# Moving the layer-0 weight spill out of the matmul sequence into a paced side generator with its own staging tile

A Trainium2 kernel in Tile, reviewed for correctness before it was run.

## The reference

~~~python
import math
import jax, jax.numpy as jnp
from jax import lax
import numpy as np
D_MODEL = 1024
BATCH = 1
SEQ = 1024
DEPTH = 2
CHUNK = 64
N_MIXERS = 2
MLA_HEADS = 8
MLA_Q_LORA = 512
MLA_KV_LORA = 256
MLA_NOPE = 128
MLA_ROPE = 64
MLA_V = 128
ROPE_THETA = 10000.0
Q_BLOCK = 128
ML_HEADS = 4
ML_DV = D_MODEL // ML_HEADS
ML_DK = ML_DV // 2
D_FF = 2816
CONV_W = 3
EPS = 1e-6
N_MLA_LAYERS = (DEPTH + N_MIXERS - 1) // N_MIXERS
N_ML_LAYERS = DEPTH // N_MIXERS
kernel_name = "hybrid_mla_mlstm_convffn_adaln"
def rms_norm(x, gain=None):
    x32 = x.astype(jnp.float32)
    y = x32 * lax.rsqrt(jnp.mean(x32 * x32, axis=-1, keepdims=True) + EPS)
    if gain is not None:
        y = y * gain.astype(jnp.float32)
    return y.astype(x.dtype)
def rope_tables(positions):
    inv_freq = 1.0 / (ROPE_THETA ** (jnp.arange(0, MLA_ROPE, 2, dtype=jnp.float32) / MLA_ROPE))
    ang = positions.astype(jnp.float32)[..., None] * inv_freq
    return jnp.cos(ang), jnp.sin(ang)
def apply_rope(t, cos, sin):
    t32 = t.astype(jnp.float32)
    t1, t2 = jnp.split(t32, 2, axis=-1)
    out = jnp.concatenate([t1 * cos - t2 * sin, t1 * sin + t2 * cos], axis=-1)
    return out.astype(t.dtype)
def mla_mixer(h, cos, sin, w_in, q_norm, w_q_up, kv_norm, w_kv_up, w_out):
    B, S, _ = h.shape
    proj = h @ w_in
    cq, ckv, k_rope = jnp.split(proj, [MLA_Q_LORA, MLA_Q_LORA + MLA_KV_LORA], axis=-1)
    q = (rms_norm(cq, q_norm) @ w_q_up).reshape(B, S, MLA_HEADS, MLA_NOPE + MLA_ROPE)
    q_nope = q[..., :MLA_NOPE]
    q_rope = apply_rope(q[..., MLA_NOPE:], cos[:, :, None, :], sin[:, :, None, :])
    k_rope = apply_rope(k_rope, cos, sin)
    kv = (rms_norm(ckv, kv_norm) @ w_kv_up).reshape(B, S, MLA_HEADS, MLA_NOPE + MLA_V)
    k_nope, v = kv[..., :MLA_NOPE], kv[..., MLA_NOPE:]
    scale = (MLA_NOPE + MLA_ROPE) ** -0.5
    n_blk = S // Q_BLOCK
    k_chunk = jnp.arange(S) // CHUNK
    def to_blocks(t):
        return t.reshape(B, n_blk, Q_BLOCK, *t.shape[2:]).swapaxes(0, 1)
    def attend(args):
        qn, qr, blk = args
        s = (jnp.einsum('bqhd,bkhd->bhqk', qn, k_nope)
             + jnp.einsum('bqhr,bkr->bhqk', qr, k_rope)).astype(jnp.float32) * scale
        q_chunk = (blk * Q_BLOCK + jnp.arange(Q_BLOCK)) // CHUNK
        allowed = k_chunk[None, :] <= q_chunk[:, None]
        s = jnp.where(allowed, s, -jnp.inf)
        p = jax.nn.softmax(s, axis=-1).astype(v.dtype)
        return jnp.einsum('bhqk,bkhd->bqhd', p, v)
    o = lax.map(attend, (to_blocks(q_nope), to_blocks(q_rope), jnp.arange(n_blk)))
    o = o.swapaxes(0, 1).reshape(B, S, MLA_HEADS * MLA_V)
    return o @ w_out
def mlstm_mixer(h, w_in, b_gates, head_norm, w_out):
    B, S, _ = h.shape
    NC = S // CHUNK
    H = ML_HEADS
    qk_w, v_w = H * ML_DK, H * ML_DV
    proj = h @ w_in
    q, k, v, o, gates = jnp.split(proj, [qk_w, 2 * qk_w, 2 * qk_w + v_w, 2 * qk_w + 2 * v_w], axis=-1)
    gates = gates.astype(jnp.float32) + b_gates.astype(jnp.float32)
    i_pre, f_pre = gates[..., :H], gates[..., H:]
    log_f = jax.nn.log_sigmoid(f_pre)
    def to_chunks(t, d):
        return t.astype(jnp.float32).reshape(B, NC, CHUNK, H, d).transpose(1, 0, 3, 2, 4)
    def gate_chunks(t):
        return t.reshape(B, NC, CHUNK, H).transpose(1, 0, 3, 2)
    qc = to_chunks(q, ML_DK)
    kc = to_chunks(k, ML_DK) * (ML_DK ** -0.5)
    vc = to_chunks(v, ML_DV)
    ic = gate_chunks(i_pre)
    bc = lax.cumsum(gate_chunks(log_f), axis=3)
    causal = jnp.tril(jnp.ones((CHUNK, CHUNK), dtype=bool))
    def step(carry, inp):
        C, n, m = carry
        qt, kt, vt, it, bt = inp
        dmat = jnp.where(causal, bt[..., :, None] - bt[..., None, :] + it[..., None, :], -jnp.inf)
        inter_log = bt + m[..., None]
        m_t = jnp.maximum(inter_log, jnp.max(dmat, axis=-1))
        inter_w = jnp.exp(inter_log - m_t)
        s_mat = jnp.einsum('bhtd,bhsd->bhts', qt, kt) * jnp.exp(dmat - m_t[..., None])
        num = (inter_w[..., None] * jnp.einsum('bhvd,bhtd->bhtv', C, qt)
               + jnp.einsum('bhts,bhsv->bhtv', s_mat, vt))
        den = inter_w * jnp.einsum('bhd,bhtd->bht', n, qt) + jnp.sum(s_mat, axis=-1)
        h_out = num / jnp.maximum(jnp.abs(den), jnp.exp(-m_t))[..., None]
        b_last = bt[..., -1]
        w_log = b_last[..., None] - bt + it
        m_new = jnp.maximum(b_last + m, jnp.max(w_log, axis=-1))
        decay = jnp.exp(b_last + m - m_new)
        ws = jnp.exp(w_log - m_new[..., None])
        C_new = decay[..., None, None] * C + jnp.einsum('bhs,bhsv,bhsd->bhvd', ws, vt, kt)
        n_new = decay[..., None] * n + jnp.einsum('bhs,bhsd->bhd', ws, kt)
        return (C_new, n_new, m_new), h_out
    init = (jnp.zeros((B, H, ML_DV, ML_DK), jnp.float32),
            jnp.zeros((B, H, ML_DK), jnp.float32),
            jnp.zeros((B, H), jnp.float32))
    _, hc = lax.scan(step, init, (qc, kc, vc, ic, bc))
    hs = hc.transpose(1, 0, 3, 2, 4).reshape(B, S, H, ML_DV)
    hs = hs * lax.rsqrt(jnp.mean(hs * hs, axis=-1, keepdims=True) + EPS)
    hs = hs * head_norm.astype(jnp.float32).reshape(H, ML_DV)
    y = hs.reshape(B, S, v_w) * jax.nn.sigmoid(o.astype(jnp.float32))
    return y.astype(h.dtype) @ w_out
def conv_ffn(h, w_up, conv_w, conv_b, w_down):
    a, g = jnp.split(h @ w_up, 2, axis=-1)
    a = lax.conv_general_dilated(a, conv_w[:, None, :], window_strides=(1,),
                                 padding=[(CONV_W - 1, 0)],
                                 dimension_numbers=('NWC', 'WIO', 'NWC'),
                                 feature_group_count=D_FF) + conv_b
    return (jax.nn.gelu(a, approximate=False) * g) @ w_down
def setup_inputs(seed: int = 0) -> dict:
    key = jax.random.key(seed)
    ks = iter(jax.random.split(key, 32))
    D = D_MODEL
    def nrm(shape, fan_in, mult=1.0):
        return jax.random.normal(next(ks), shape, jnp.float32) * (mult * fan_in ** -0.5)
    def gain(shape):
        return 1.0 + 0.02 * jax.random.normal(next(ks), shape, jnp.float32)
    x = jax.random.normal(next(ks), (BATCH, SEQ, D), jnp.float32)
    c = jax.random.normal(next(ks), (BATCH, D), jnp.float32)
    offset = jax.random.randint(next(ks), (BATCH,), 0, 4096, dtype=jnp.int32)
    positions = offset[:, None] + jnp.arange(SEQ, dtype=jnp.int32)[None, :]
    mod_w = nrm((DEPTH, D, 6 * D), D, 0.5)
    mod_b = 0.02 * jax.random.normal(next(ks), (DEPTH, 6 * D), jnp.float32)
    NA = N_MLA_LAYERS
    mla_w_in = nrm((NA, D, MLA_Q_LORA + MLA_KV_LORA + MLA_ROPE), D)
    mla_q_norm = gain((NA, MLA_Q_LORA))
    mla_w_q_up = nrm((NA, MLA_Q_LORA, MLA_HEADS * (MLA_NOPE + MLA_ROPE)), MLA_Q_LORA)
    mla_kv_norm = gain((NA, MLA_KV_LORA))
    mla_w_kv_up = nrm((NA, MLA_KV_LORA, MLA_HEADS * (MLA_NOPE + MLA_V)), MLA_KV_LORA)
    mla_w_out = nrm((NA, MLA_HEADS * MLA_V, D), MLA_HEADS * MLA_V)
    NB = N_ML_LAYERS
    ml_w_in = nrm((NB, D, 2 * ML_HEADS * ML_DK + 2 * ML_HEADS * ML_DV + 2 * ML_HEADS), D)
    i_bias = 0.1 * jax.random.normal(next(ks), (NB, ML_HEADS), jnp.float32)
    f_bias = (jnp.linspace(3.0, 6.0, ML_HEADS, dtype=jnp.float32)[None, :]
              + 0.1 * jax.random.normal(next(ks), (NB, ML_HEADS), jnp.float32))
    ml_b_gates = jnp.concatenate([i_bias, f_bias], axis=-1)
    ml_head_norm = gain((NB, ML_HEADS * ML_DV))
    ml_w_out = nrm((NB, ML_HEADS * ML_DV, D), ML_HEADS * ML_DV)
    ffn_w_up = nrm((DEPTH, D, 2 * D_FF), D)
    ffn_conv_w = nrm((DEPTH, CONV_W, D_FF), CONV_W)
    ffn_conv_b = 0.02 * jax.random.normal(next(ks), (DEPTH, D_FF), jnp.float32)
    ffn_w_down = nrm((DEPTH, D_FF, D), D_FF)
    final_norm = gain((D,))
    return {"x": x, "c": c, "positions": positions,
            "mod_w": mod_w, "mod_b": mod_b,
            "mla_w_in": mla_w_in, "mla_q_norm": mla_q_norm, "mla_w_q_up": mla_w_q_up,
            "mla_kv_norm": mla_kv_norm, "mla_w_kv_up": mla_w_kv_up, "mla_w_out": mla_w_out,
            "ml_w_in": ml_w_in, "ml_b_gates": ml_b_gates, "ml_head_norm": ml_head_norm,
            "ml_w_out": ml_w_out,
            "ffn_w_up": ffn_w_up, "ffn_conv_w": ffn_conv_w, "ffn_conv_b": ffn_conv_b,
            "ffn_w_down": ffn_w_down, "final_norm": final_norm}
def reference(x, c, positions, mod_w, mod_b,
              mla_w_in, mla_q_norm, mla_w_q_up, mla_kv_norm, mla_w_kv_up, mla_w_out,
              ml_w_in, ml_b_gates, ml_head_norm, ml_w_out,
              ffn_w_up, ffn_conv_w, ffn_conv_b, ffn_w_down, final_norm):
    cos, sin = rope_tables(positions)
    c_act = jax.nn.silu(c)
    for i in range(DEPTH):
        mod = c_act @ mod_w[i] + mod_b[i]
        sh_a, sc_a, g_a, sh_f, sc_f, g_f = [t[:, None, :] for t in jnp.split(mod, 6, axis=-1)]
        h = rms_norm(x) * (1 + sc_a) + sh_a
        j = i // N_MIXERS
        if i % N_MIXERS == 0:
            y = mla_mixer(h, cos, sin, mla_w_in[j], mla_q_norm[j], mla_w_q_up[j],
                          mla_kv_norm[j], mla_w_kv_up[j], mla_w_out[j])
        else:
            y = mlstm_mixer(h, ml_w_in[j], ml_b_gates[j], ml_head_norm[j], ml_w_out[j])
        x = x + g_a * y
        h = rms_norm(x) * (1 + sc_f) + sh_f
        x = x + g_f * conv_ffn(h, ffn_w_up[i], ffn_conv_w[i], ffn_conv_b[i], ffn_w_down[i])
    return rms_norm(x, final_norm)
_drawn_inputs = setup_inputs
def setup_inputs(seed=0):
    import zlib
    import numpy as np
    out = dict(_drawn_inputs(seed))
    spreads = {}
    factors = {'mla_q_norm': 8.0,
     'mla_kv_norm': 8.0,
     'ml_head_norm': 47.937,
     'ffn_conv_b': 21.526,
     'final_norm': 8.943}
    for name, (base, spread) in spreads.items():
        noise = np.random.default_rng([zlib.crc32(name.encode()), seed]).standard_normal(out[name].shape)
        drawn = base * np.exp(spread * noise) if base else spread * noise
        out[name] = __import__('jax').numpy.asarray(drawn.astype(out[name].dtype))
    for name, factor in factors.items():
        out[name] = (out[name] * factor).astype(out[name].dtype)
    return out
~~~

## The kernel before

This version passed the check below.

Parts that the change does not touch are left out, as marked.

~~~python
import math
from contextlib import ExitStack
import numpy as np
import concourse.bass as bass
import concourse.tile as tile
from concourse import mybir
from concourse.masks import make_identity
from concourse._compat import with_exitstack
F32 = mybir.dt.float32
F32R = mybir.dt.float32r
I32 = mybir.dt.int32
AF = mybir.ActivationFunctionType
ALU = mybir.AluOpType
AX = mybir.AxisListType
P = 128
D = 1024
S = 1024
KT = D // P
WIN = 832
HS = 512
NH = 8
MH = 4
NC = 8
FT = 22
EPS = 1e-6
QSCALE = (128 + 64) ** -0.5
KSCALE = 128 ** -0.5
NEG = -3.0e38
AFTER_SSQ = 6
EVAC = (7, 9)
INNER = 5
EARLY = 2
DVA = 258
QK1 = 5
SCALE_ACT = ((0, 0), (1, 0), (1, 1))
STEPS = "nspppnspppoooonmooso", "nnsposppooponpmspoopo"
XW = (4, 2)
WARM = 14
W0, W0_RSTD, WF, WF_RSTD = (6, 10), (4, 8), (4, 5), (4, 4)
SHARE = 7
GATES = (2, 20, 24, 28)
MODS = (0,) * 4 + (2,) * 11 + (3,)
BS = 3
K_SSQ, K_ROWS, K_ROPE, K_NORM = 2, 4, 3, 3
ROWS_A = ((),) * 6 + ((0, 1, 2, 3), (4, 5))
ROWS_B = ((6, 7), (), (8, 9, 10, 11), (12, 13, 14), (), (), (), ())
K_SHIFT = 0
AFTER_RSTD = 3
AHEAD, LOOK, RAWS, MRAWS = 4, (7, 5), 5, 2
X_WAIT, X_RSTD = (12, 3), (8, 3)
TURN = 2
XB = (2, 0)
HB = ((4, 3), (1, 5))
_W = [("mb0", 48), ("mb1", 48), ("qn", 4), ("kvn", 2), ("hn", 8), ("fn", 8), ("invf", 1), ("mg", 3), ("gb", 2),
      ("cw0", 66), ("cb0", 22), ("cw1", 66), ("cb1", 22)]
COL = {}
# ... lines 57 to 60 left out
NCOL = _o
COLS = ((0, COL["cw0"]), (COL["cw0"], COL["cw1"]), (COL["cw1"], NCOL))
INVF = [
# ... lines 64 to 72 left out
PAIRS = tuple((U_MQ + i, U_MK + i) for i in range(4)) + ((U_MO, U_MO + 1),)
OG = 2
TWO_PI = 2.0 * math.pi
# ... lines 76 to 78 left out
MAGIC = 1.5 * 2.0 ** 23
PI_IN = 3.1415925
@with_exitstack
def trunk_kernel(ctx: ExitStack, tc: tile.TileContext, xT, pos, c_d, cols_d, mod_w, win, winT, w0, w1, wf, wd, out):
    nc = tc.nc
    PSUM = bass.MemoryType.PSUM
# ... lines 85 to 89 left out
    cst = ctx.enter_context(tc.tile_pool(name="cst", bufs=1))
    blk = ctx.enter_context(tc.tile_pool(name="blk", bufs=1))
    dram = ctx.enter_context(tc.tile_pool(name="dram", bufs=1, space=bass.MemoryType.DRAM))
    psA = ctx.enter_context(tc.tile_pool(name="psA", bufs=4, space=PSUM))
    def phase(name, **kw):
        st = ExitStack()
        p = st.enter_context(tc.tile_pool(name=name, bufs=1, reuse_waits="tile", **kw))
        return st, p
    wst, wp, wbufs, wraws = None, None, 3, 2
    ctx.callback(lambda: wst and wst.close())
    def open_weights(bufs, raws):
        nonlocal wst, wp, wbufs, wraws
        if wst is not None:
# ... lines 103 to 105 left out
    def block(i, shape, dt, name):
        return blk.tile(shape, dt, tag=f"b{i}", name=nm(name))
    crow = cst.tile([P, D], F32, name="crow")
    nc.sync.dma_start(crow, c_d.broadcast_to([P, D]))
    act.activation(crow, crow, AF.Silu)
    cols = [cst.tile([P, COLS[0][1]], F32, name="cols"), None, None]
    ident = cst.tile([P, P], F32, name="ident")
    make_identity(nc, ident)
    ones = cst.tile([P, 1], F32, name="ones")
    pool.memset(ones, 1.0)
    nhalf = cst.tile([P, 4], F32, name="nhalf")
    pool.memset(nhalf, -0.5)
    modc = [cst.tile([P, 48], F32, name=f"modc{i}") for i in range(2)]
# ... lines 119 to 123 left out
    def load_cols(i, p):
        a, b = COLS[i]
        if i > 0:
            cols[i] = p.tile([P, b - a], F32, name=f"cols{i}")
        nc.sync.dma_start(cols[i], cols_d[:, a:b])
    def mm_tile(name):
        return psA.tile([P, HS], F32, tag="mm", name=nm(name))
    def unit(src, w=1024):
        raw = wp.tile([P, 1024], F32, tag="wraw", bufs=wraws, name=nm("wraw"))[:, 0:w]
        nc.sync.dma_start(raw, src)
        hi = wp.tile([P, 1024], F32R, tag="whi", bufs=wbufs, name=nm("whi"))[:, 0:w]
        lo = wp.tile([P, 1024], F32R, tag="wlo", bufs=wbufs, name=nm("wlo"))[:, 0:w]
        act.activation(hi, raw, AF.Copy)
        dve.tensor_tensor(lo, raw, hi.bitcast(F32), ALU.subtract)
        return hi, lo
    def mm3(ps, ls, rs, first, last, more=False):
        lh, ll = ls
        rh, rl = rs
# ... lines 142 to 145 left out
    def turns():
        for e in list(queue):
            e[0] -= 1
            if e[0] == 0:
                queue.remove(e)
                e[1]()
    def mm2(ps, u, rs, first, last):
        rh, rl = rs
        both = lambda: pe.matmul(ps, u, rh, start=first, stop=last)
# ... lines 155 to 181 left out
    class Squares:
        def __init__(self, p, w=HS, share=False, bufs=2, eng=None, pin=False, sqs=2):
            tile_ = lambda tag, n, size=HS: p.tile([P, size], F32, tag=f"{tag}{size}", bufs=n, name=nm(tag))[:, 0:w]
# ... lines 185 to 202 left out
    def rstd_cols(ssq, n, ps=None):
# ... lines 204 to 209 left out
        var = cst.tile([P, 4], F32, tag="var", bufs=2, name=nm("var"))
        rstd = cst.tile([P, 4], F32, tag="rstd", bufs=2, name=nm("rstd"))
# ... lines 212 to 220 left out
    def rstd_later(ssq, n, key, then, wait=None, ps=None, turn=AFTER_RSTD):
        def cols_():
            rstd = rstd_cols(ssq, n, ps)
            later(turn, lambda: then(to_rows(rstd, ssq.w, ps)), key)
        later(wait or AFTER_SSQ, cols_, key)
    def norm_k(p, x, rb, l, j, k, hhi, hlo):
        sh = modc[l][:, j * 8 + k:j * 8 + k + 1]
        sc = modc[l][:, (j + 1) * 8 + k:(j + 1) * 8 + k + 1]
        t = p.tile([P, 1024], F32, tag="raw", bufs=RAWS, name=nm("nt"))[:, 0:HS]
# ... lines 230 to 248 left out
    def tab_tile(i, dt, name):
        return pt.tile([P, S], dt, tag=f"t{i}", name=nm(name))
# ... lines 251 to 253 left out
    psS = stS.enter_context(tc.tile_pool(name="psS", bufs=1, space=PSUM, reuse_waits="tile"))
# ... lines 255 to 258 left out
    us = [[(p0w if k < INNER else p0).tile([P, w], F32R, name=f"win{j}{k}") for j, w in (("h", 896), ("l", 768))]
# ... lines 260 to 262 left out
    def small(name):
        return psS.tile([P, HS], F32, tag="sm", bufs=1, name=nm(name))
# ... lines 265 to 292 left out
    def in_acc():
        return [mm_tile("ia") for _ in range(4)] + [psS.tile([P, HS], F32, tag="ia", bufs=3, name=nm("ia"))
                                                    for _ in range(3)]
    def rope_tables(scr):
        Q = S // 4
# ... lines 298 to 315 left out
        cs_d = dram.tile([3, 4, 32, Q], F32, name="csd")
# ... lines 317 to 325 left out
    def x_rows(hf):
        def keep_rb(rb):
            rbs[hf] = p0.tile([P, HS], F32, tag="rbs", bufs=2, name=nm("rbs"))
# ... lines 329 to 341 left out
    rows, shrow, inb = [], None, cst.tile([P, 7], F32, name="inb")
    def load_row():
        r = len(rows)
        if r < KT + 7:
            i = r % 6
            rows.append(tab_tile(i, F32, "row") if i < 4 else p0.tile([P, D], F32, tag=f"row{i}", name=nm("row")))
# ... lines 348 to 489 left out
    psB = stB.enter_context(tc.tile_pool(name="psB", bufs=1, space=PSUM, reuse_waits="tile"))
    o_d = [[dram.tile([P, HS], F32, name=f"od{hf}_{i}") for i in range(NH)] for hf in range(2)]
# ... lines 492 to 540 left out
    qrs = [pa.tile([P, S], F32R, name=f"qr{i}") for i in range(3)]
    def scores(q, kk, qr, hf):
        p = p_a[:, 0:4 * HS].rearrange("p (i s) -> p i s", i=4) if hf == 0 else block(1, [P, 4, S], F32, "p")
        for i in range(4):
            qs, qrs_ = slice(i * P, (i + 1) * P), slice(hf * HS + i * P, hf * HS + (i + 1) * P)
            L = (hf * 4 + i + 1) * P
            ps = psB.tile([P, 1024], F32, tag="sc", bufs=2, name=nm("sc"))
# ... lines 548 to 558 left out
            nmx = pa.tile([P, 1], F32, tag="nmx", bufs=4, name=nm("nmx"))
            sm = pa.tile([P, 1], F32, tag="sm", bufs=4, name=nm("sm"))
# ... lines 561 to 564 left out
            rs = pa.tile([P, 1], F32, tag="rs", bufs=4, name=nm("rs"))
# ... lines 566 to 571 left out
    def attend(p, v, i, hf, head):
        nk = hf * 4 + 4
        def turn(kt):
# ... lines 575 to 578 left out
            ph = pa.tile([P, HS], F32R, tag="ph", bufs=TURN + 1, name=nm("ph"))
            pl = pa.tile([P, HS], F32R, tag="pl", bufs=TURN + 1, name=nm("pl"))
# ... lines 581 to 597 left out
        ot = pa.tile([P, HS], F32, tag="ot", bufs=1, name=nm("ot"))
# ... lines 599 to 640 left out
    def projections():
        for g in range(NH // 2):
# ... lines 643 to 648 left out
            def k_of(i, hf):
                if hf == 0:
                    kks[i] = [pa.tile([P, S], F32R, tag=f"k{j}", bufs=2, name=nm("k")) for j in range(2)]
                proj_k(kks[i], part(kvu, i * 256, 256), hf)
            def q_of(i, hf):
                q = qs[i, hf] = [pa.tile([P, HS], F32R, tag=f"q{j}", bufs=2, name=nm("q")) for j in range(2)]
                proj_q(q, part(qnu, i * 512, 512), hf)
            for i in range(2):
                for hf in range(2):
# ... lines 658 to 664 left out
                    yield qs[i, hf], kks[i], qr[i], kvu, i, hf, g * 2 + i
    def piece(gen, n=1):
        for _ in range(n):
            next(gen, None)
# ... lines 669 to 719 left out
    def open_ffn(i):
# ... lines 721 to 723 left out
        psC = stP.enter_context(tc.tile_pool(name="psC", bufs=1, space=PSUM, reuse_waits="tile"))
# ... lines 725 to 727 left out
    def out_proj(px, psC, osrc, us, w, l, early=0):
        def up_ps(name):
            return psC.tile([P, HS], F32, tag="up", bufs=4, name=nm(name))
# ... lines 731 to 733 left out
        for hf in range(2):
# ... lines 735 to 737 left out
            for m in range(KT):
# ... lines 739 to 744 left out
                store_x(2 * l, hf, m, x)
                ssq.keep(x[:, m, :]) if hf and m == KT - 1 else ssq.add(x[:, m, :])
            if hf == 0:
                hh, hl = h_tiles(0)
# ... lines 749 to 751 left out
        for n, i in (("T1", 1), ("B22", 6), ("T2", 5), ("T3", 7)):
            t = (px if i > 5 else blk).tile([P, KT, HS], F32R, tag=f"b{i}", name=nm(n))
# ... lines 754 to 764 left out
    def two(t, k):
        return t[:, k:k + 2, :]
    def split_two(t, k, src):
        act.activation(two(t[0], k), src, AF.Copy)
        dve.tensor_tensor(two(t[1], k), src, two(t[0], k).bitcast(F32), ALU.subtract)
    def split_t(t, j, src, eng):
        act.activation(t[0][:, j, :], src, AF.Copy)
        eng.tensor_tensor(t[1][:, j, :], src, t[0][:, j, :].bitcast(F32), ALU.subtract)
    def operands_first(x, rb, l, hh, hl, j=3):
        for k in range(0, KT, 2):
# ... lines 775 to 778 left out
    def operands_second(px, xs, rb, l, T, j=3, kept=None, t4_home=0):
        x1, x2 = xs
        for k in range(0, KT, 2):
            by_rows(x2, k, rb)
            for i in (k, k + 1):
                h_of(x2, i, l, x2[:, i, :], j)
                if kept and i < 4:
                    nc.sync.dma_start(kept[i], x2[:, i, :])
        low = (0, 2)
# ... lines 788 to 792 left out
        def rest():
            yield
            for k in low:
                dve.tensor_tensor(two(x1, k), two(x2, k + 4), two(x1, k), ALU.subtract)
                split_two(T["T2"], k, two(x1, k))
            yield
            for k in low:
                dve.tensor_tensor(two(x2, k), two(x2, k + 4), two(x2, k), ALU.subtract)
                split_two(T["T3"], k, two(x2, k))
            yield
            t4 = home(px, t4_home, F32R, "T4")
            T["T4"] = t4[:, 0:4], t4[:, 4:8]
            for k in low:
# ... lines 806 to 809 left out
    def home(px, i, dt, name):
        return (px if i > 5 else blk).tile([P, KT, HS], dt, tag=f"b{i}", name=nm(name))
    def mlp(px, psC, T, l, u_d, pd, done, cols, extra=None, scaled=None, store=None, more=None, spill=None, homes=(6, 0), first=None):
# ... lines 813 to 815 left out
        def raw(m, i):
            t = px.tile([P, 1024], F32, tag="raw", bufs=RAWS, name=nm("raw"))
            nc.sync.dma_start(t, wf[l, m, i])
            return t
        room = []
        def wop(src, eng):
            if not room:
                t = [wp.tile([P, 1024], F32R, tag=f"w{j}", bufs=wbufs, name=nm(f"w{j}")) for j in ("hi", "lo")]
                room.extend([x[:, i * HS:(i + 1) * HS] for x in t] for i in range(2))
            hi, lo = [v[:, 0:src.shape[-1]] for v in room.pop(0)]
            act.activation(hi, src, AF.Copy)
            eng.tensor_tensor(lo, src, hi.bitcast(F32), ALU.subtract)
            return hi, lo
        def weights_of(raw, room_for=None):
            def w_a(g):
                g["ra"] = raw(g["m"], 0)
                return wop(g["ra"][:, 0:HS], dve)
            def w_s1(g):
                g["rg"] = raw(g["m"], 1)
                t = room_for() if room_for else wp.tile([P, 1024], F32, tag="wraw", bufs=wraws, name=nm("wsum"))
                g["s"], g["t"] = t[:, 0:HS], t[:, HS:]
                dve.tensor_tensor(g["s"], g["rg"][:, 0:HS], g["rg"][:, HS:], ALU.add)
                return wop(g["s"], dve)
            def w_s4(g):
                if g["again"]:
                    g["ra"] = raw(g["m"], 0)
                dve.tensor_tensor(g["s"], g["s"], g["ra"][:, 0:HS], ALU.subtract)
                dve.tensor_tensor(g["t"], g["ra"][:, HS:], g["s"], ALU.subtract)
                return wop(g["t"], dve)
            def w_s3(g):
                dve.tensor_tensor(g["t"], g["ra"][:, 0:HS], g["rg"][:, 0:HS], ALU.subtract)
                return wop(g["t"], dve)
            def w_g2(g):
                if "rg" not in g:
                    g["rg"] = raw(g["m"], 1)
                return wop(g["rg"][:, HS:], dve)
            return {1: w_a, 2: lambda g: wop(g["ra"][:, HS:], dve), 3: w_s4, 4: w_g2,
                    5: w_s1, 6: lambda g: wop(g["s"], dve), 7: w_s3}
        def prod(ps, w, t, first, T=T):
            need(T["B11" if t in ("B11", "B21") else "T1"])
            for j in range(4):
                mm3(ps, wk(w, j), (T[t][0][:, j, :], T[t][1][:, j, :]), first and j == 0, j == 3, not first)
        def bank(name):
            return psC.tile([P, HS], F32, tag="up", bufs=4, name=nm(name))
        def half_a(g):
            return pf.tile([P, HS + 2], F32, tag="a", bufs=5, name=nm("a"))
        def conv(g, a):
            t = pf.tile([P, HS], F32, tag="ct", bufs=4, name=nm("ct"))
# ... lines 864 to 884 left out
        def p5(g, w):
            g["D"] = bank("pd")
            prod(g["D"], w, "T1", True)
            g["g2"] = pf.tile([P, HS], F32, tag="g2", bufs=2, name=nm("g2"))
            with tc.high_priority():
                act.activation(g["g2"], g["D"], AF.Copy)
        def p3(g, w):
            prod(g["D"], w, "B22", False)
            a = g["a2"] = half_a(g)
            dve.tensor_copy(a[:, 0:2], g["a1"][:, HS:HS + 2])
            with tc.high_priority():
                act.activation(a[:, 2:], g["D"], AF.Copy)
        def p6(g, w):
            prod(g["A"], w, "T2", False)
            with tc.high_priority():
                dve.tensor_tensor(g["a2"][:, 2:], g["a2"][:, 2:], g["A"], ALU.add)
            g["t1"] = conv(g, g.pop("a1"))
            g["t2"] = conv(g, g.pop("a2"))
        def p7(g, w):
            prod(g["A"], w, "T3", False)
            with tc.high_priority():
                dve.tensor_tensor(g["g2"], g["g2"], g["A"], ALU.add)
            out(g, 1, g["t2"], g["g2"])
        def p4(g, w):
            prod(g["A"], w, "T4", False)
            with tc.high_priority():
                out(g, 0, g["t1"], g["A"])
        def sequence(groups, made, run):
            seq = [(k, g) for g in groups[:AHEAD] for k in (1, 2)]
            a, b = groups[0:2], groups[2:4]
            for k, pair in ((5, a), (3, a), (6, a), (7, a), ((5, 4), b), (3, b), (6, b), (7, b), (4, b)):
                seq += [(k, g) for g in pair] if k != (5, 4) else [(5, b[0]), (5, b[1]), (4, a[0]), (4, a[1])]
            for n in range(AHEAD, len(groups)):
                prev = (lambda k: [(k, groups[n - 1])]) if n > AHEAD else lambda k: []
                g = groups[n]
                seq += [(5, g), (1, g), *prev(7), (2, g), *prev(4), (3, g), (6, g)]
            seq += [(k, groups[-1]) for k in (7, 4)]
            return [(lambda k=k, g=g: made[k](g), lambda w, k=k, g=g: run[k](g, w)) for k, g in seq]
        seq = sequence([{"m": m, "again": m < AHEAD} for m in range(FT)], weights_of(raw),
                       {1: p1, 2: p2, 3: p3, 4: p4, 5: p5, 6: p6, 7: p7})
        if first is not None:
            seq[:len(FIRST)] = [(lambda i=i: first(i), seq[i][1]) for i in range(len(FIRST))]
        if spill is not None:
            items = list(spilled(weights_of, spill[:2], 2, spill[2]))
            for n in range(SPILL[2]):
                m = len(items) // SPILL[2]
                at = SPILL[0] + n * (SPILL[1] + m)
                seq[at:at] = items[n * m:n * m + m]
        ends = {k: len(seq) - 1 - i for i, k in enumerate((4, 7, 6, 3, 0, 2, 0, 1, 5))}
        hooks = {}
        def hook(i, fn):
            hooks.setdefault(i, []).append(fn)
        order = [(g, op) for g in range(len(DG)) for op in ORD[g]]
        Q, ops, xs, W = {}, {}, [None, None], {}
        where = {"q11": ("A", 0, 1), "q21": ("A", 1, 1), "q12": ("B", 0, 0), "q22": ("B", 1, 0)}
        def q(g, name):
            k0, n = DG[g]
            t, i, hf = where[name]
            if (g, t) not in Q:
                Q[g, t] = home(px, 2 if t == "A" else homes[0], F32, "q")
            v = Q[g, t][:, 4 * i:4 * i + n]
            if (g, name) not in Q:
                Q[g, name] = v
                for j in range(n):
                    nc.sync.dma_start(v[:, j, :], u_d[k0 + i * n + j][hf])
            return v
        def operand(i):
            g, op = order[i]
            n = DG[g][1]
            t = blk.tile([P, KT, HS], F32R, tag=f"b{SLOT[i % 4]}", name=nm("U"))
            ops[i] = t[:, 0:4], t[:, 4:8]
            src, a, b = {"B11": ("q11", None, None), "B21": ("q21", None, None), "B22": ("q22", None, None),
                         "T1": ("q11", "q12", "q11"), "T2": ("q11", "q22", "q11"), "T3": ("q12", "q22", "q12"),
                         "T4": ("q21", "q21", "q11")}[op]
            src, a, b = [v and q(g, v) for v in (src, a, b)]
            for k0, k1 in ((0, 2), (2, n)):
                w = src[:, k0:k1, :]
                hi, lo = [v[:, k0:k1, :] for v in ops[i]]
                if a is not None:
                    dve.tensor_tensor(w, a[:, k0:k1, :], b[:, k0:k1, :], ALU.subtract)
                act.activation(hi, w, AF.Copy)
                dve.tensor_tensor(lo, w, hi.bitcast(F32), ALU.subtract)
                yield
        def whole_operand(i):
            for _ in operand(i):
                pass
        def block_of(g, p, b):
            k0, n = DG[g]
            if (g, p, b) not in W:
                t = (pd[0] if b > 1 else px).tile([P, 1024], F32, tag="raw1" if b > 1 else "raw",
# ... lines 975 to 981 left out
        def two_sum(g, p):
            W[g, p, "s"] = wp.tile([P, 1024], F32, tag="wraw", bufs=wraws, name=nm("wsum"))[:, 0:2 * DG[g][1] * P]
            dve.tensor_tensor(W[g, p, "s"], block_of(g, p, 2), block_of(g, p, 3), ALU.add)
            return W[g, p, "s"]
        def derive(g, p):
            if (g, p, "d") not in W:
                W[g, p, "d"] = True
                sm, a11, a12, a21 = W[g, p, "s"], *[block_of(g, p, b) for b in range(3)]
# ... lines 990 to 992 left out
        def d_two(g, p, op):
            if op in ("B11", "B21"):
                src, eng = block_of(g, p, int(op == "B21")), dve
            elif op == "T1":
                src, eng = two_sum(g, p), dve
            elif op == "T4":
                src, eng = block_of(g, p, 3), dve
            else:
                derive(g, p)
                src = {"B22": block_of(g, p, 2), "T2": W[g, p, "s"], "T3": block_of(g, p, 0)}[op]
                eng = dve
            n = src.shape[-1]
            hi, lo = [wp.tile([P, 1024], F32R, tag=f"w{j}", bufs=wbufs, name=nm(f"w{j}"))[:, 0:n] for j in ("hi", "lo")]
            act.activation(hi, src, AF.Copy)
            eng.tensor_tensor(lo, src, hi.bitcast(F32), ALU.subtract)
            for i in range(2):
                W[g, p + i, op] = [x[:, i * n // 2:(i + 1) * n // 2] for x in (hi, lo)]
        def d_w(g, p, op):
            if (g, p, op) not in W:
                d_two(g, p, op)
            return W[g, p, op]
        bank_a, bank_d, stats = {}, {}, {}
        def d_run(i, p, w, t0=0, width=HS):
            g, op = order[i]
            n = DG[g][1]
            if op == "B11":
# ... lines 1019 to 1024 left out
            for j in range(n):
                mm3(ps[:, cs], wk(w, j), (ops[i][0][:, j, cs], ops[i][1][:, j, cs]), first and j == 0, j == n - 1, not first)
            hf, m = {"B11": (1, p), "B21": (1, p), "T1": (0, p + 4), "B22": (0, p), "T2": (0, p), "T3": (0, p + 4),
                     "T4": (1, p + 4)}[op]
            gate_x(xs[hf][:, m, cs], m, ps[:, cs], l, 5)
            if g == len(DG) - 1 and op in ("B22", "T3", "B21", "T4"):
                for c0, cw_ in ((0, HS),) if hf == 0 else cols:
                    if t0 <= c0 < t0 + width:
                        if (hf, c0) not in stats:
                            stats[hf, c0] = Squares(pd[0], cw_, bufs=sum(c[1] == cw_ for c in ((0, HS), *cols)),
                                                    sqs=2 if cw_ == HS else 4)
                        with tc.high_priority():
                            if op == "T4" and (p == 3 or p == 2 and c0 > 0):
                                stats[hf, c0].keep(xs[hf][:, m, c0:c0 + cw_])
                            else:
                                stats[hf, c0].add(xs[hf][:, m, c0:c0 + cw_])
                        if store is not None:
                            store(hf, m, xs[hf])
                        if scaled is not None:
                            scaled(xs[hf][:, m, c0:c0 + cw_], m)
            if g == len(DG) - 1 and p == 3 and op in ("T3", "T4"):
                done(hf, t0, width, xs[hf], stats[hf, t0])
        def load_x_tiles(hf):
            xs[hf] = home(px, 7 if hf else homes[1], F32, "x")
            for m in range(KT):
                nc.sync.dma_start(xs[hf][:, m, :], x_d[2 * l][hf][m])
        def turn():
            stF.close()
            st, p = phase("pd", side="right")
            pd.extend((p, st))
        for i in REST:
            hook(i, lambda: (need(T["T1"]), piece(T["rest"])))
        hook(ends[5], lambda: whole_operand(0))
        hook(ends[2], lambda: whole_operand(1))
        hook(ends[3], lambda: (q(0, "q12"), q(0, "q22")))
        hook(ends[7], lambda: load_x_tiles(1))
        hook(ends[4] + 2, turn)
        hook(ends[4] + 2, lambda: load_x_tiles(0))
        for i, (g, op) in enumerate(order):
            parts = cols if i == len(order) - 1 else ((0, HS),)
            gen = []
            for t0, width in parts:
                for p in range(4):
                    if i == 0 and p in (0, 2):
                        hook(len(seq) - 1, lambda p=p: whole_operand(2 + p // 2))
                    if p == 0 and t0 == 0 and 0 < i and i + 3 < len(order):
                        hook(len(seq) - 1, lambda i=i, gen=gen: gen.append(operand(i + 3)))
                    if p in (0, 2) and t0 == 0 and 0 < i and i + 3 < len(order):
                        hook(len(seq) - 1, lambda gen=gen, p=p: piece(gen[0], 1 + p))
                    make = lambda g=g, p=p, op=op: d_w(g, p, op)
                    seq.append((make, lambda w, i=i, p=p, t0=t0, width=width: d_run(i, p, w, t0, width)))
        e = ends[4]
        seq[e:e + 3] = [*seq[e + 1:e + 3], seq[e]]
        base = len(seq)
        if more is not None:
            seq += more(weights_of, prod, bank, sequence, lambda i, fn: hook(base + i, fn))
        ws = []
        for i, (_, run_) in enumerate(seq):
            while len(ws) < len(seq) and len(ws) <= i + LOOK[(i - base if i >= base else i) >= 2 * AHEAD]:
                ws.append(seq[len(ws)][0]())
            run_(ws[i])
            for fn in hooks.get(i, ()):
                fn()
            if extra is not None and i < ends[4] + 1:
                extra(i)
    SLOT = (1, 4, 3, 5)
    DG = ((0, 4), (8, 4), (16, 3))
    REST = (7, 8, 10)
    DOTS = 28
    SPILL = (40, 24, 4)
    FIRST = [(k, m) for m in range(4) for k in (1, 2)] + [(k, m) for k in (5, 3, 6, 7) for m in range(2)]
    def spilled(weights_of, spill, home, items):
        rooms, groups = [], {}
        def room_for():
            if not rooms:
                t = block(home, [P, 4, 1024], F32, "sp")
                rooms.extend([t[:, i, :] for i in range(4)])
            rooms.append(rooms.pop(0))
            return rooms[-1]
        made = weights_of(lambda m, i: spill[0](room_for(), m, i), room_for)
        for k, m in items:
            g = groups.setdefault(m, {"m": m, "again": False})
            yield (lambda k=k, g=g: made[k](g)), (lambda w, k=k, m=m: spill[1](k, m, w))
    ff_d = [[dram.tile([P, 1024], F32, name=f"ff{i}{j}") for j in "hl"] for i in range(len(FIRST) // 2)]
    ff_w = {}
    def ff_load(t, m, i):
        nc.sync.dma_start(t, wf[1, m, i])
        return t
    def ff_store(k, m, hl):
        i = FIRST.index((k, m))
        for d, v in zip(ff_d[i // 2], hl):
            nc.sync.dma_start(d[:, i % 2 * HS:(i % 2 + 1) * HS], v.bitcast(F32))
    def up_spill():
        load, store = spill_units(1, w1, U_OUT1)
        ff = sorted(FIRST, key=lambda x: (x[1], (1, 2, 5, 3, 6, 7).index(x[0])))
        items = [(k, m) for m in range(4) for k in (1, 2, 5, 3, 6, 7, 4)] + [(k, m + 4) for k, m in ff]
        return (lambda t, m, i: load(t, m, i) if m < 4 else ff_load(t, m - 4, i),
                lambda k, m, w: store(k, m, w) if m < 4 else ff_store(k, m - 4, w), items)
    def ff_first(i):
        if i % 2 == 0:
            w = [wp.tile([P, 1024], F32R, tag=f"w{j}", bufs=wbufs, name=nm(f"w{j}")) for j in ("hi", "lo")]
            for v, d in zip(w, ff_d[i // 2]):
                nc.gpsimd.dma_start(v, d.bitcast(F32R))
            for j in range(2):
# ... lines 1129 to 1131 left out
    ORD = (("B11", "B21", "T1", "B22", "T2", "T3", "T4"),) * 2 + (("B11", "T1", "T2", "B22", "T3", "B21", "T4"),)
    x_d = [[[dram.tile([P, HS], F32, name=f"xd{i}_{hf}_{m}") for m in range(KT)] for hf in range(2)] for i in range(3)]
    u_d = [[[dram.tile([P, HS], F32, name=f"ud{l}_{m}_{hf}") for hf in range(2)] for m in range(FT)] for l in range(2)]
    SEVEN = {1: "B11", 2: "B21", 5: "T1", 6: "T2", 3: "B22", 7: "T3", 4: "T4"}
    wo_d = [{(op, p): [dram.tile([P, 1024], F32, name=f"wo{l}{op}{p}{j}") for j in "hl"]
             for op in SEVEN.values() for p in (0, 2)} for l in range(2)]
    def spill_units(l, w, u0):
        def load(t, m, i):
            nc.sync.dma_start(t, w[u0 + m + 4 * i])
            return t
        def store(k, m, hl):
            for d, v in zip(wo_d[l][SEVEN[k], m // 2 * 2], hl):
                nc.sync.dma_start(d[:, m % 2 * HS:(m % 2 + 1) * HS], v.bitcast(F32))
        return load, store
    class OutProj:
        ORDER = "B11", "T1", "T2", "B22", "T3", "B21", "T4"
        HOME = {"B11": 3, "T1": 4, "T2": 1, "B22": 7, "T3": 3, "B21": 7, "T4": 1}
# ... lines 1149 to 1151 left out
        def load(self, op, p):
            w = [wp.tile([P, 1024], F32R, tag=f"w{j}", bufs=wbufs, name=nm(f"w{j}")) for j in ("hi", "lo")]
            for v, d in zip(w, wo_d[self.l][op, p]):
                nc.gpsimd.dma_start(v, d.bitcast(F32R))
            for i in range(2):
                self.w[op, p + i] = [v[:, i * HS:(i + 1) * HS] for v in w]
        def ahead(self, op, p, n=2):
            todo = [(o, q) for o in self.ORDER for q in (0, 2)]
            i = todo.index((op, p // 2 * 2)) + n
            if p % 2 == 0 and i < len(todo):
                self.load(*todo[i])
        def operand(self, px, op):
            q = {"q12": self.o[0][:, 0:4], "q22": self.o[0][:, 4:8], "q11": self.o[1][:, 0:4], "q21": self.o[1][:, 4:8]}
            src, a, b = {"B11": ("q11", None, None), "B21": ("q21", None, None), "B22": ("q22", None, None),
                         "T1": ("q11", "q12", "q11"), "T2": ("q11", "q22", "q11"), "T3": ("q12", "q22", "q12"),
                         "T4": ("q21", "q21", "q11")}[op]
            t = home(px, self.HOME[op], F32R, "U")
            self.ops[op] = t[:, 0:4], t[:, 4:8]
            for k in (0, 2):
                w = two(q[src], k)
                if a is not None:
                    dve.tensor_tensor(w, two(q[a], k), two(q[b], k), ALU.subtract)
                split_two(self.ops[op], k, w)
        def product(self, op, p, bank):
# ... lines 1176 to 1181 left out
            for j in range(4):
                mm3(ps, wk(self.w[op, p], j), [v[:, j, :] for v in self.ops[op]], first and j == 0, j == 3, not first)
            return ps
        def add(self, xs, op, p, ps):
# ... lines 1186 to 1189 left out
    O_WAIT, O_RSTD = (6, 3), (4, 3)
    def out_seven(job, px, psC, xs, l):
        def up_ps(name):
            return psC.tile([P, HS], F32, tag="up", bufs=4, name=nm(name))
# ... lines 1194 to 1224 left out
    mods = mod_steps(((0, 5), (1, 1), (1, 0)), lambda: pF[0].tile([P, D], F32, tag="mraw", bufs=1, name=nm("mraw")))
    hT, hx = {}, [None, None]
    b12_d = [dram.tile([P, HS], F32, name=f"b12d{k}") for k in range(4)]
    qk_d = [[[dram.tile([P, HS], F32, name=f"qkd{hd}_{i}_{hf}") for hf in range(2)] for i in range(2)]
            for hd in range(MH)]
    og_d = [[dram.tile([P, HS], F32, name=f"ogd{m}_{hf}") for hf in range(2)] for m in range(OG)]
    va_d = dram.tile([P, 1024], F32, name="vad")
    gtok = cst.tile([P, 2 * MH, NC], F32, name="gtok")
    def up_bank(name):
        return psC.tile([P, HS], F32, tag="up", bufs=4, name=nm(name))
    def done(hf, t0, w, x, ssq):
# ... lines 1236 to 1241 left out
        else:
            for n, i in (("T1", 1), ("B22", 2), ("T2", 6), ("T3", 5)):
                t = (px if i > 5 else blk).tile([P, KT, HS], F32R, tag=f"b{i}", name=nm(n))
# ... lines 1245 to 1250 left out
    def mixer_products(weights_of, prod, bank, sequence, hook):
        def unit_raw(m, i):
            t = px.tile([P, 1024], F32, tag="raw", bufs=RAWS, name=nm("raw"))
            nc.sync.dma_start(t, w1[PAIRS[m][i]])
            return t
        def held(tag, shape, bufs):
            return pD[0].tile(shape, F32, tag=tag, bufs=bufs, name=nm("c"))[:, 0:HS]
# ... lines 1258 to 1305 left out
        def b12():
            t = block(1, [P, KT, HS], F32R, "B12")
            hT["B12"] = t[:, 0:4], t[:, 4:8]
            for k in (0, 2):
                r = px.tile([P, 1024], F32, tag="raw", bufs=RAWS, name=nm("raw")).rearrange("p (k t) -> p k t", k=2)
# ... lines 1311 to 1314 left out
        def v_first(j, w):
# ... lines 1316 to 1322 left out
            if j == 2:
                v = pD[0].tile([P, 1024], F32, tag="raw1", bufs=4, name=nm("v"))
# ... lines 1325 to 1352 left out
    psD = stQ.enter_context(tc.tile_pool(name="psD", bufs=4, space=PSUM, reuse_waits="tile"))
    ys = [block(i, [P, KT, HS], F32, "y") for i in (5, 0)]
    def qk_load(hd):
        r = []
        for i, t in enumerate(("qT", "kT")):
            r.append([pm.tile([P, HS], F32, tag=f"{t}{hf}", name=nm(t)) for hf in range(2)])
# ... lines 1359 to 1365 left out
    R = MH * NC
    def px(name):
        return psD.tile([P, HS], F32, tag="mx", name=nm(name))
    def gt(name, w=P):
        return pm.tile([R, w], F32, name=name)
    def va_tiles():
        hi, lo = [pm.tile([P, 8, w], F32R, tag=f"va{w}", name=nm("va")) for w in (DVA, 256)]
# ... lines 1373 to 1403 left out
    def pair(tag):
        return [pm.tile([P, HS], F32R, tag=f"{tag}{j}", bufs=2, name=nm(tag)) for j in "hl"]
    def split(t, tag):
        hi, lo = pair(tag)
        act.activation(hi, t, AF.Copy)
# ... lines 1409 to 1411 left out
    def load_rows(hd, hf):
        o = (hd * NC + hf * 4) * P
        e, ib = crow[:, hf * HS:(hf + 1) * HS], pm.tile([P, HS], F32, tag="ib", name=nm("ib"))
# ... lines 1415 to 1446 left out
    def chain(hd, pre, va, res):
# ... lines 1448 to 1452 left out
        def state(cc):
            pc = px("pc")[:, 0:DVA]
            mm3(pc, part(cc, 2), vs(cc), True, True)
            Cn = pm.tile([P, DVA], F32, tag="C", bufs=2, name=nm("C"))
            hi, lo = [pm.tile([P, DVA], F32R, tag=f"C{j}", bufs=3, name=nm("C")) for j in "hl"]
# ... lines 1458 to 1467 left out
        for hf in range(2):
            ob = pm.tile([P, 4, DVA], F32, tag="ob", bufs=2, name=nm("ob"))
            ss = pm.tile([P, 4], F32, tag="ss", bufs=2, name=nm("ss"))
# ... lines 1471 to 1483 left out
            d = pm.tile([P, 4], F32, tag="d", bufs=2, name=nm("d"))
            dve.scalar_tensor_tensor(d, den, -1.0, gcol[:, o:o + 4], ALU.mult, ALU.max)
            dve.tensor_tensor(d, d, den, ALU.max)
            r = pm.tile([P, 4], F32, tag="r", bufs=2, name=nm("r"))
# ... lines 1488 to 1491 left out
            s = pm.tile([P, 4], F32, tag="s", bufs=2, name=nm("s"))
# ... lines 1493 to 1512 left out
    crow2 = pm.tile([P, D], F32, name="crow2")
    nc.sync.dma_start(crow2, c_d.broadcast_to([P, D]))
    act.activation(crow2, crow2, AF.Silu)
    mods = mod_steps(((1, 2), (1, 4), (1, 3)),
                     lambda: pm.tile([P, D], F32, tag="mraw", bufs=MRAWS, name=nm("mraw")), crow2)
# ... lines 1518 to 1520 left out
    v0 = wp.tile([P, 1024], F32, tag="wraw", bufs=wraws, name=nm("v0"))
# ... lines 1522 to 1534 left out
    grow = pm.tile([1, 2 * R], F32, name="grow")
    mend = pm.tile([1, R], F32, name="mend")
    mprow = pm.tile([1, R], F32, name="mprow")
# ... lines 1538 to 1541 left out
    gcol = pm.tile([P, 4 * R], F32, name="gcol")
    g_d = [dram.tile([1, R * P], F32, name=f"gd{i}") for i in range(2)]
# ... lines 1544 to 1604 left out
    GA, GWS, GEM, GDEC = range(4)
# ... lines 1606 to 1651 left out
    T = out_seven(job, px, psC, xs, 1)
    mods = mod_steps(((1, 5),), lambda: pF[0].tile([P, D], F32, tag="mraw", bufs=1, name=nm("mraw")))
# ... lines 1654 to 1662 left out
    def done(hf, t0, w, x, ssq):
        rstd_later(ssq, D, xs, lambda rb: final(x, hf, t0, w, rb), WF[hf],
                   lambda name: psC.tile([P, HS], F32, tag="up", bufs=4, name=nm(name)), WF_RSTD[hf])
# ... lines 1666 to 1677 left out
def arrange(inputs):
# ... lines 1679 to 1695 left out
    put("invf", np.tile(invf, 4)[:, None])
    put("mg", np.tile(np.array([[MAGIC, -MAGIC, math.pi / 2]], f), (P, 1)))
# ... lines 1698 to 1737 left out
def kernel(**inputs):
# ... lines 1739 to 1742 left out
    for name, a in arrange(inputs):
        arrays[f"in_{name}"] = a
        args.append(nc.dram_tensor(f"in_{name}", a.shape, mybir.dt.from_np(a.dtype), kind="ExternalInput").ap())
    args.append(nc.dram_tensor("out_0", (KT, P, S), F32, kind="ExternalOutput").ap())
# ... lines 1747 to 1751 left out
~~~

## The change

During layer 0's up-projection, the kernel splits layer 1's output-projection weights and the first sixteen layer-1 FFN operands into hi/lo halves and parks them in DRAM. The old form inserted these items into the product sequence, where they took slots of the `whi`/`wlo` weight ring. The new form gives the spill one `b2` tile with four rows: two raw rows, one scratch row and one hi/lo row. A generator advances it on chosen trips, so the matmul weight ring serves only real products.

~~~diff
--- before.py
+++ after.py
@@ -825,9 +825,9 @@
             hi, lo = [v[:, 0:src.shape[-1]] for v in room.pop(0)]
             act.activation(hi, src, AF.Copy)
             eng.tensor_tensor(lo, src, hi.bitcast(F32), ALU.subtract)
             return hi, lo
-        def weights_of(raw, room_for=None):
+        def weights_of(raw, room_for=None, wop=wop):
             def w_a(g):
                 g["ra"] = raw(g["m"], 0)
                 return wop(g["ra"][:, 0:HS], dve)
             def w_s1(g):
@@ -923,14 +923,9 @@
         seq = sequence([{"m": m, "again": m < AHEAD} for m in range(FT)], weights_of(raw),
                        {1: p1, 2: p2, 3: p3, 4: p4, 5: p5, 6: p6, 7: p7})
         if first is not None:
             seq[:len(FIRST)] = [(lambda i=i: first(i), seq[i][1]) for i in range(len(FIRST))]
-        if spill is not None:
-            items = list(spilled(weights_of, spill[:2], 2, spill[2]))
-            for n in range(SPILL[2]):
-                m = len(items) // SPILL[2]
-                at = SPILL[0] + n * (SPILL[1] + m)
-                seq[at:at] = items[n * m:n * m + m]
+        spills = spilled(weights_of, spill) if spill is not None else iter(())
         ends = {k: len(seq) - 1 - i for i, k in enumerate((4, 7, 6, 3, 0, 2, 0, 1, 5))}
         hooks = {}
         def hook(i, fn):
             hooks.setdefault(i, []).append(fn)
@@ -1084,28 +1079,47 @@
                 ws.append(seq[len(ws)][0]())
             run_(ws[i])
             for fn in hooks.get(i, ()):
                 fn()
-            if extra is not None and i < ends[4] + 1:
+            if i < ends[4] - 1 and i >= SPILL[0] and i % 8 in SPILL[1]:
+                piece(spills)
+            if extra is not None and i < FT * 7:
                 extra(i)
     SLOT = (1, 4, 3, 5)
     DG = ((0, 4), (8, 4), (16, 3))
     REST = (7, 8, 10)
     DOTS = 28
-    SPILL = (40, 24, 4)
+    SPILL = (34, (1, 4, 7))
     FIRST = [(k, m) for m in range(4) for k in (1, 2)] + [(k, m) for k in (5, 3, 6, 7) for m in range(2)]
-    def spilled(weights_of, spill, home, items):
-        rooms, groups = [], {}
-        def room_for():
-            if not rooms:
-                t = block(home, [P, 4, 1024], F32, "sp")
-                rooms.extend([t[:, i, :] for i in range(4)])
-            rooms.append(rooms.pop(0))
-            return rooms[-1]
-        made = weights_of(lambda m, i: spill[0](room_for(), m, i), room_for)
-        for k, m in items:
-            g = groups.setdefault(m, {"m": m, "again": False})
-            yield (lambda k=k, g=g: made[k](g)), (lambda w, k=k, m=m: spill[1](k, m, w))
+    def spilled(weights_of, spill):
+        load, store, items = spill
+        t = block(2, [P, 4, 1024], F32, "sp")
+        groups = {}
+        def raw(m, i):
+            load(t[:, i, :], m, i)
+            return t[:, i, :]
+        def split(src, eng):
+            hi, lo = [t[:, 3, j * HS:(j + 1) * HS].bitcast(F32R) for j in range(2)]
+            act.activation(hi, src, AF.Copy)
+            eng.tensor_tensor(lo, src, hi.bitcast(F32), ALU.subtract)
+            return hi, lo
+        made = weights_of(lambda m, i: groups[m]["raws"][i], lambda: t[:, 2, :], split)
+        def fetch(m, i):
+            if m is not None:
+                groups.setdefault(m, {"m": m, "again": False, "raws": {}})["raws"][i] = raw(m, i)
+        order = list(dict.fromkeys(m for _, m in items))
+        after = dict(zip(order, order[1:] + [None]))
+        last = {(m, i): max(n for n, (k, v) in enumerate(items) if v == m and (i == 0 or k in (4, 5, 7)))
+                for m in order for i in range(2) if i == 0 or any(v == m and k in (4, 5, 7) for k, v in items)}
+        for i in range(2):
+            fetch(order[0], i)
+        yield
+        for n, (k, m) in enumerate(items):
+            store(k, m, made[k](groups[m]))
+            for i in range(2):
+                if last.get((m, i), last[m, 0]) == n:
+                    fetch(after[m], i)
+            yield
     ff_d = [[dram.tile([P, 1024], F32, name=f"ff{i}{j}") for j in "hl"] for i in range(len(FIRST) // 2)]
     ff_w = {}
     def ff_load(t, m, i):
         nc.sync.dma_start(t, wf[1, m, i])
~~~

## The check

The check is the build for the chip, then a run in the instruction-level simulator with its race detector on. The run must end, and the outputs must be finite and agree with the reference within bounds. The ways it can end:

A. it passes
B. a data race: two accesses to the same memory (SBUF, PSUM or DRAM) that nothing orders, a PSUM bank conflict among them
C. a semaphore race: a wait that different increments can meet, or an increment or clear that is not ordered with a wait and can change what the wait sees
D. deadlock or hang: instructions wait on each other for ever, whether the build finds the cycle, the simulator stops, or the run times out
E. NaN or inf turns up in an output or on the way
F. wrong values: finite, but they differ from the reference by more than the check allows
G. a read of memory that was never written or still holds another tile's data, or an access out of bounds
H. the build refuses the kernel: no space, an operand or instruction that the hardware rules do not allow, or a check of the builder such as low-precision accumulation
I. the chip stops the program with an error

## The review, before the run

**Trip count against generator steps (least trusted).** `spilled` yields once after the two initial `fetch` calls, then once per item.
- `items` holds 4 × 7 = 28 output-projection entries.
- `FIRST` adds 8 + 8 = 16 more, so there are 44 items. Running all of them takes 45 `next` calls.
- Without the inserted items, `sequence` gives 8 + 20 + 124 + 2 = 154 entries (`FT * 7`), so `ends[4]` is 153.
- The gate is `i < ends[4] - 1 and i >= SPILL[0] and i % 8 in SPILL[1]`, which means 34 ≤ i ≤ 151 with residue 1, 4 or 7.
- Trips 36 and 39 give two calls. Trips 40..151 are 14 full periods of 8 and give 42. The total is 44.

The first call only fetches, so 43 items run and item 43 never does. `spills` is local to `mlp`, and the diff adds no drain after the loop. The old code placed all 44 items in `seq` (4 × 11), so none was dropped there.

**What the missing item is.** `ff` is sorted by m and then by k, so the last entry is `(2, 3)`, stored under m = 7. `FIRST.index((2, 3))` is 7. `ff_store` would therefore write columns 512..1023 of both tiles in `ff_d[3]`. Item 42, `(1, 7)`, writes only columns 0..511.

In layer 1, `ff_first(6)` loads each whole tile with `nc.gpsimd.dma_start(v, d.bitcast(F32R))`. Half of that read has no writer. Each `ff_d` tile has its own bytes in the DRAM pool, and no older data lies there. The simulator's fill is NaN, and entry 7 of layer 1's sequence would multiply by it. Tile orders a read after its writes, but it cannot supply a write that was never issued.

**Slot `b2` at the tail.** `hook(ends[5], lambda: whole_operand(0))` runs at i = 145. It calls `q(0, "q11")`, whose home is `b2`. Hooks run before `piece(spills)`, so the spill touches its `b2` tile at 145, 148 and 151, after the code has already written the next tile of that tag.
- The new tile's first write must wait for those accesses.
- The spill steps use only their own tile, the input weights and their DRAM targets. They take no `wp` slot and need no operand of the down projection.
- They can be scheduled ahead of the blocked write, so no cycle follows. The result is a delay, with some remaining risk of a build-time deadlock.

**Raw rows 0 and 1.** `last[m, 0]` is the group's final item, and `last[m, 1]` is its final use among k = 4, 5, 7. k = 3 and 6 read only `ra` and `s`. Groups 6 and 7 have no such k and fall back to `last[m, 0]`. Each prefetch is emitted after the last reader, and Tile orders the write after that read. Safe.

**Scratch row 2 and hi/lo row 3.** Groups run one after another, so `s` and `t` of one group are dead before the next `w_s1`. Row 3 is single-buffered: the next ACT write waits for the previous store DMA. This is slow but ordered.

**Arithmetic.** The order 1, 2, 5, 3, 6, 7, 4 is unchanged. `"again": False` keeps `ra`, and `rg` is set by k = 5 before k = 7 and 4. Values match the old path.

**Types and shapes.** Row 3 splits into two 512-column views bitcast to F32R, and every `src` is 512 wide. `store` bitcasts to F32 as before. `[P, 4, 1024]` F32 is the same 16 KiB per partition as the other `b2` tiles.

**Weight ring.** At the start the main path makes eight operands, the current one and seven ahead, which fills four hi/lo pairs. 154 is even, so the half-tile `room` pairing still ends clean.

**`extra`.** The bound is now 154, where the spill used to stretch it to 198. The caller is not shown. If the modulation steps needed the extra trips, that would be a second unwritten read.

**PSUM and semaphores.** No bank use changes, and all waits come from Tile.

The build should finish. The run should then stop on the half-written `ff_d[3]`, reported either as an unwritten read or as NaN.

Chances: A 5, B 1, C 1, D 14, E 18, F 4, G 55, H 2, I 0.
Forecast: G.

## The result

The version produced NaN or inf.

~~~text
NonfiniteError: ff3h_4265 has 65536 nan elements, 50%
~~~

## The repair

A later version passed the same check. Against the failing version:

~~~diff
--- before.py
+++ after.py
@@ -1074,27 +1074,27 @@
         if more is not None:
             seq += more(weights_of, prod, bank, sequence, lambda i, fn: hook(base + i, fn))
         ws = []
         for i, (_, run_) in enumerate(seq):
             while len(ws) < len(seq) and len(ws) <= i + LOOK[(i - base if i >= base else i) >= 2 * AHEAD]:
                 ws.append(seq[len(ws)][0]())
             run_(ws[i])
             for fn in hooks.get(i, ()):
                 fn()
-            if i < ends[4] - 1 and i >= SPILL[0] and i % 8 in SPILL[1]:
+            if i < ends[4] - 1 and i >= SPILL[0] and i % 5 in SPILL[1]:
                 piece(spills)
             if extra is not None and i < FT * 7:
                 extra(i)
     SLOT = (1, 4, 3, 5)
     DG = ((0, 4), (8, 4), (16, 3))
     REST = (7, 8, 10)
     DOTS = 28
-    SPILL = (34, (1, 4, 7))
+    SPILL = (34, (1, 3))
     FIRST = [(k, m) for m in range(4) for k in (1, 2)] + [(k, m) for k in (5, 3, 6, 7) for m in range(2)]
     def spilled(weights_of, spill):
         load, store, items = spill
         t = block(2, [P, 4, 1024], F32, "sp")
         groups = {}
         def raw(m, i):
             load(t[:, i, :], m, i)
             return t[:, i, :]
         def split(src, eng):
~~~

## Which parts matter

Each of these was run through the same check:

- only the part of the repair at lines 1083 to 1083 (from `if i < ends[4] - 1 and i >= SPILL[0] and i % 8 in SPILL[1]:`) of the failing version: passed the check
- only the part of the repair at lines 1091 to 1091 (from `SPILL = (34, (1, 4, 7))`) of the failing version: produced NaN or inf, as before

## Why

The fault is a step count that comes out one short. `spilled` yields once after its two opening `fetch` calls and then once per item, so N items need N + 1 calls of `piece(spills)`.

- **Items.** There are 4 × 7 = 28 output-projection items and 16 from `FIRST`, so 44 items and 45 calls.
- **Calls.** Layer 0's `sequence` has 8 + 20 + 124 + 2 = 154 entries, so `ends[4]` is 153. The gate `i < ends[4] - 1 and i >= SPILL[0] and i % 8 in SPILL[1]` covers trips 34 to 151. With `SPILL = (34, (1, 4, 7))` it opens at 36 and 39, then three times in each of the 14 periods from 40 to 151. That is 44 calls.

The first call only fetches, so 43 items run. Nothing drains the generator after the loop. The old code put all 44 items into `seq` (4 × 11), so none was left over.

The dropped item is the last of `ff` in sorted order, `(2, 3)`. `FIRST.index((2, 3))` is 7, so `ff_store` would have written columns 512..1023 of `ff_d[3]`, high and low. The item before it, `(1, 3)`, wrote only columns 0..511. Layer 1's `ff_first` loads the tiles whole with `nc.gpsimd.dma_start(v, d.bitcast(F32R))`.

The message fits exactly. `ff3h` is the high tile of `ff_d[3]`, and 128 × 512 = 65536 elements is half of it.

The runs of parts decide which line of the repair matters:

| Version | Trips that open the gate, 34..151 | Calls | Result |
|---|---|---|---|
| failing | 1, 4, 7 mod 8 | 44 | NaN |
| `i % 5` only | 1, 4 mod 5 (7 cannot occur) | 48 | passed |
| `SPILL = (34, (1, 3))` only | 1, 3 mod 8 | 29 | NaN |
| both | 1, 3 mod 5 | 47 | passed |

The `i % 5` line alone cures the fault, because every item is now stored before it is read. The `SPILL` line is not needed. Alone it makes the shortage worse: 29 calls run exactly the 28 output-projection items and leave all sixteen FFN operands unstored. Its only effect in the full repair is on pacing.

The cure is real but rests on a margin. With both lines there are two calls to spare, and there is still no drain or assertion, so an `items` list longer by three or more, or a gate narrower by three or more calls, would bring the fault back. By the same count, starting at 33 with the old residues gives 45 calls (33 mod 8 is 1). That is not run. An assertion that the generator is exhausted would guard it, also not run.

The other parts of the change are cleared, as far as this check goes, by the passing runs. The staging tile in `b2`, its two raw rows, the single hi/lo row and the `extra` bound `FT * 7` are all unchanged there. In the full repair the 45th call falls on trip 146, after `hook(ends[5], lambda: whole_operand(0))` at 145, so one late use of the old `b2` tile still builds and runs.

Not settled: whether the error was raised at the load of `ff3h` or by a later inspection, and which tile the `SPILL`-only run named.

## On a chip

Yes. By the code, the load would take whatever bytes lie in the unwritten half of `ff_d[3]` and use them as the hi and lo weights of product `(2, 3)` in layer 1, so the output would be wrong or non-finite unless those bytes happened to be the right ones. Nothing shown says what unwritten DRAM holds on the chip, nor that the chip would report anything.

## The review in hindsight

The review named the cause exactly: 44 calls against 45, item `(2, 3)` dropped, and columns 512..1023 of `ff_d[3]` read without a writer. It chose another letter, G at 55 against E at 18.

The step that missed is "reported either as an unwritten read or as NaN", which left the form of the report open and then leaned to the unwritten read. The review already held what pointed the other way. It had written that "no older data lies there" because each `ff_d` tile has its own bytes, which removes the case of another tile's data. It had also written "The simulator's fill is NaN". In this run the tool reported the NaN in the half-written DRAM tile as non-finite data.

The remaining worry about slot `b2` at the tail was reasonable to raise. The full repair still uses the old tile at trip 146, after the hook at 145, and passes.

## What to carry to other kernels

When work moves from a list that is always consumed to a generator advanced on chosen loop trips, count the calls the gate allows and compare them with the generator's yields, including any opening yield that does no item. Then ask what happens to the remainder: without a drain or an assertion, the last items vanish silently. In this simulator run the dropped store into a fresh DRAM tile showed up far from the gate, as NaN over the missing fraction of the tile, and the tile's name with that fraction pointed to the missing item. On a chip the unwritten bytes need not be NaN, so the count has to be checked in the code.
